# A change to a kernel

A Trainium2 kernel in raw Bass. Each change is traced through the code before it is run; then its result is given, and at the end why.

## The inputs

From the reference program:

~~~python
D_MODEL = 1024
BATCH = 1
SEQ = 256
DEPTH = 2
POOL_GROUPS = 4
POOL_GROUP_DIM = 64
POOL_WINDOWS = (2, 4, 8, 16)
POOL_DIM = POOL_GROUPS * POOL_GROUP_DIM
ATT_HEADS = 8
HEAD_DIM = 64
ATT_DIM = ATT_HEADS * HEAD_DIM
MOBA_BLOCK = 256
MOBA_TOPK = 3
MOBA_Q_CHUNK = 64
ROPE_THETA = 10000.0
SGU_GROUPS = 4
SGU_GROUP_DIM = 64
SGU_DIM = SGU_GROUPS * SGU_GROUP_DIM
SGU_CHUNK = 128
CONV_DIM = 256
CONV_WIDTH = 31
N_BRANCH = 4
FF_DIM = -(-8 * D_MODEL // (3 * 256)) * 256
IN_DIM = POOL_DIM + 3 * ATT_DIM + 2 * SGU_DIM + 2 * CONV_DIM
EPS = 1e-6
NEG = -1e30
kernel_name = 'hybrid_pool_moba_sgu_conv_gated_block'
_drawn_inputs = setup_inputs
def setup_inputs(seed: int = 0) -> dict:
    key = jax.random.key(seed)
    ks = jax.random.split(key, 32)
    L, D = DEPTH, D_MODEL
    def nrm(k, shape, scale):
        return jax.random.normal(k, shape, jnp.float32) * scale
    x = nrm(ks[0], (BATCH, SEQ, D), 1.0)
    positions = (jax.random.randint(ks[1], (BATCH, 1), 0, 1024) + jnp.arange(SEQ)[None, :]).astype(jnp.int32)
    return {
        'x': x,
        'positions': positions,
        'norm_mix_g': 1.0 + nrm(ks[2], (L, D), 0.05),
        'w_in': nrm(ks[3], (L, D, IN_DIM), D ** -0.5),
        'w_gate': nrm(ks[4], (L, D, N_BRANCH * D), D ** -0.5),
        'b_gate': nrm(ks[5], (L, N_BRANCH * D), 0.1),
        'pool_w': nrm(ks[6], (L, POOL_GROUPS, POOL_GROUP_DIM, POOL_GROUP_DIM), POOL_GROUP_DIM ** -0.5),
        'pool_scale': 1.0 + nrm(ks[7], (L, POOL_DIM), 0.1),
        'sgu_norm_g': 1.0 + nrm(ks[8], (L, SGU_DIM), 0.05),
        'sgu_norm_b': nrm(ks[9], (L, SGU_DIM), 0.02),
        'sgu_w': nrm(ks[10], (L, SGU_GROUPS, SGU_CHUNK, SGU_CHUNK), SGU_CHUNK ** -0.5),
        'sgu_b': 1.0 + nrm(ks[11], (L, SGU_GROUPS, SGU_CHUNK), 0.1),
        'conv_w': nrm(ks[12], (L, CONV_WIDTH, CONV_DIM), CONV_WIDTH ** -0.5),
        'conv_b': nrm(ks[13], (L, CONV_DIM), 0.02),
        'conv_norm_g': 1.0 + nrm(ks[14], (L, CONV_DIM), 0.05),
        'conv_norm_b': nrm(ks[15], (L, CONV_DIM), 0.02),
        'w_proj_a': nrm(ks[16], (L, POOL_DIM, D), POOL_DIM ** -0.5),
        'w_proj_b': nrm(ks[17], (L, ATT_DIM, D), ATT_DIM ** -0.5),
        'w_proj_c': nrm(ks[18], (L, SGU_DIM, D), SGU_DIM ** -0.5),
        'w_proj_d': nrm(ks[19], (L, CONV_DIM, D), CONV_DIM ** -0.5),
        'w_o': nrm(ks[20], (L, D, D), D ** -0.5),
        'norm_ffn_g': 1.0 + nrm(ks[21], (L, D), 0.05),
        'w_ffn_in': nrm(ks[22], (L, D, 2 * FF_DIM), D ** -0.5),
        'w_ffn_out': nrm(ks[23], (L, FF_DIM, D), FF_DIM ** -0.5),
        'final_norm_g': 1.0 + nrm(ks[24], (D,), 0.05),
    }
def setup_inputs(seed=0):
    import zlib
    import numpy as np
    out = dict(_drawn_inputs(seed))
    spreads = {}
    factors = {'sgu_norm_g': 3.877,
     'sgu_norm_b': 8.0,
     'conv_b': 3.351,
     'conv_norm_b': 6.914,
     'conv_norm_g': 3.013}
    for name, (base, spread) in spreads.items():
        noise = np.random.default_rng([zlib.crc32(name.encode()), seed]).standard_normal(out[name].shape)
        drawn = base * np.exp(spread * noise) if base else spread * noise
        out[name] = __import__('jax').numpy.asarray(drawn.astype(out[name].dtype))
    for name, factor in factors.items():
        out[name] = (out[name] * factor).astype(out[name].dtype)
    return out
~~~

## The kernel

This version passes the check below. Parts that the changes do not touch are left out, as marked.

~~~python
from contextlib import ExitStack
import numpy as np
import concourse.bass as bass
from concourse import mybir
ALU = mybir.AluOpType
ACT = mybir.ActivationFunctionType
AX = mybir.AxisListType
F32 = mybir.dt.float32
F32R = mybir.dt.float32r
BF16 = mybir.dt.bfloat16
I32 = mybir.dt.int32
P = 128
# ... lines 13 to 18 left out
RING = 3
UC = 256
# ... lines 21 to 28 left out
U_PROJ_B = U_PROJ_A + 2
U_PROJ_D = U_PROJ_A + 4
U_GATE_D = U_PROJ_A + 5
U_WO = U_GATE_D + 4
U_FFN = U_WO + 4
FF_STEPS = 11
UNITS = U_FFN + 3 * FF_STEPS
USES = UNITS // RING
FF_ITERS = 4
U_LOOP = U_FFN + 2
# ... lines 39 to 41 left out
def gate_of(u):
    if U_GATE <= u < U_PROJ_A:
        i, dp = divmod(u - U_GATE, 4)
        return GATE_BRANCH[i], dp
    if U_GATE_D <= u < U_WO:
# ... lines 47 to 61 stand in the diff
ROWS = {"b_gate": (0, 32), "pool_scale": (32, 2), "conv_b": (34, 2), "conv_norm_g": (36, 2),
        "conv_norm_b": (38, 2), "conv_w": (40, 62)}
N_ROWS = 102
DVE_CHAIN_PER_LAYER = 80
POOL_CHAIN_PER_LAYER = 8
PRE_DVE_OUT = 14
def build(nc, T, out, inv_freq, inv_count):
    L, D, IN_DIM = T["w_in"].shape
    S = T["x"].shape[1]
    FF = T["w_ffn_out"].shape[1]
    KT = D // P
# ... lines 73 to 76 left out
    assert FF == FF_STEPS * UC and UNITS % RING == 0 and U_LOOP % RING == 2
    with ExitStack() as ctx:
        def sb(name, shape, dt=F32):
            return ctx.enter_context(nc.sbuf_tensor(name, shape, dt))
        def sem(name):
            return ctx.enter_context(nc.semaphore(name))
        raw = [sb(f"raw{s}", [P, 8 * UC]) for s in range(RING)]
        w_hi = [sb(f"w_hi{s}", [P, 8 * UC], F32R) for s in range(RING)]
# ... lines 85 to 92 stand in the diff
        v_sb = sb("v_sb", [P, TT, 512])
        y_hi = sb("y_hi", [P, 10, S], F32R)
        y_lo = sb("y_lo", [P, 10, S], F32R)
        conv_h = sb("conv_h", [P, 2, 32 + S])
# ... lines 97 to 100 left out
        rms_b = sb("rms_b", [P, 1, S])
# ... lines 102 to 107 left out
        swapped = gates[:, 0:KT, :]
# ... lines 109 to 121 left out
        ff_g, ff_u, ff_a = (qk[:, 2 * i:2 * i + 2, :] for i in range(3))
# ... lines 123 to 136 left out
        causal = sb("causal", [P, P], BF16)
        ident16 = sb("ident16", [P, P], BF16)
# ... lines 139 to 146 left out
        mv = sb("mv", [P, TT, 2])
        mx = sb("mx", [P, 4])
        nmx = sb("nmx", [P, 4])
# ... lines 150 to 156 stand in the diff
        hi_ready = [sem(f"hi_ready{s}") for s in range(RING)]
        lo_ready = [sem(f"lo_ready{s}") for s in range(RING)]
        w_used = [sem(f"w_used{s}") for s in range(RING)]
        bank_free = [sem(f"bank_free{b}") for b in range(8)]
        x_ready = sem("x_ready")
# ... lines 162 to 171 left out
        gate_ready = sem("gate_ready")
        rden_ready = sem("rden_ready")
        pj_done = sem("pj_done")
# ... lines 175 to 180 stand in the diff
        par_done = sem("par_done")
        swap_in = [sem(f"swap_in{i}") for i in range(4)]
        rope_ready = sem("rope_ready")
# ... lines 184 to 225 left out
        def free_at(l, b, what, after=False):
            return l * len(BANKS[b]) + (BANKS[b].index(what) + (2 if after else 1))
        def kview(t):
            return t[:, :].rearrange("p (k n) -> p k n", n=UC)
        def wide(t):
# ... lines 231 to 236 stand in the diff
        pos_i = gates[:, 8, :].bitcast(I32)
        junk = gates[:, 24:32, :].rearrange("p k s -> p (k s)").rearrange("p (h n) -> p h n", h=4)
        block = ctx.enter_context(nc.Block())
        @block.sync
        def _(sp):
            def load(l, slot, use, src, n=UC):
                sp.wait_ge(lo_ready[slot], l * USES + use + 1)
# ... lines 244 to 246 left out
            def swap(l, i):
                sp.wait_ge(bank_free[i], free_at(l, i, f"unit{i}", True))
                sp.sem_inc(swap_claimed, 1)
                src = qk[:, 2 * i:2 * i + 2, :]
# ... lines 251 to 266 left out
            with sp.Fori(0, L) as l:
                for u in range(U_FFN):
                    slot, use = u % RING, u // RING
# ... lines 270 to 298 left out
            sp.wait_ge(x_ready, 8 * L)
# ... lines 300 to 308 left out
        def _(pool):
# ... lines 310 to 371 left out
            with pool.Fori(0, L) as l:
# ... lines 373 to 392 left out
                pool.wait_ge(bank_free[2], free_at(l, 2, "unit6", True))
                conv_taps2(l, 0, POOL_TAPS_FIRST)
                pool.wait_ge(bank_free[2], free_at(l, 2, "unit10", True))
# ... lines 396 to 409 left out
                nc.gpsimd.tensor_tensor(conv_a[:, 1, :], conv_a[:, 1, :], par[:, cb:cb + 1].to_broadcast([P, S]),
                                        ALU.add).then_inc(conv_tap2, 1)
                for i in range(8):
                    dp = i % 4
                    b, which = (4 + dp, "C") if i < 4 else (dp, "B")
                    pool.wait_ge(bank_free[b], free_at(l, b, which, True))
                    m = gates[:, 2 * dp:2 * dp + 2, :].rearrange("p f s -> p (f s)")
                    nc.gpsimd.tensor_tensor(m, m, mtmp[:, i % 2, :], ALU.add).then_inc(madd_done, 1)
            assert n[0] == POOL_CHAIN_PER_LAYER
        @block.scalar
        def _(act):
            act.dma_start(pos_i, T["positions"].to_broadcast([P, S])).then_inc(pos_in, 16)
# ... lines 422 to 431 left out
            for s in range(RING):
                act.sem_inc(w_used[s], 1)
            for b in range(8):
                act.sem_inc(bank_free[b], 1)
            def copy(o, i):
                return nc.scalar.activation(o, i, ACT.Copy)
            def split(l, slot, use):
                act.wait_ge(raw_full[slot], (l * USES + use + 1) * 16)
                act.wait_ge(w_used[slot], l * USES + use + 1)
                copy(w_hi[slot][:, :], raw[slot][:, :]).then_inc(hi_ready[slot], 1)
            def xg_hi(l, n, i):
                act.wait_ge(x_ready, l * 8 + (4 * n + i + 1))
                for f in range(2):
                    k = 2 * i + f
                    last = nc.scalar.activation(act_hi[:, k, :], x_res[:, k, :], ACT.Copy,
                                                scale=gains[:, bass.ds(l * KT + (n * L * KT + k), 1)])
                last.then_inc(act_hi_ready, 1)
            def square(l, n, i):
                act.wait_ge(x_ready, l * 8 + (4 * n + i + 1))
# ... lines 451 to 457 stand in the diff
                act.wait_ge(w_used[u % RING], l * USES + (u // RING + 2))
            def evac(l, u):
                b = u % 4
                if u < 4:
                    unit_done(l, u)
                    copy(qk[:, 2 * u:2 * u + 2, :], low(b)).then_inc(bank_free[b], 1)
# ... lines 464 to 470 left out
                elif u == 8:
                    unit_done(l, u)
                    for t in range(TT):
                        nc.scalar.activation(v_sb[:, t, :], bank[V_BANK[t]][:, :], ACT.Copy, scale=rms_t[:, t:t + 1])\
                            .then_inc(bank_free[V_BANK[t]], 1)
                elif u == 5:
                    act.wait_ge(bank_free[b], free_at(l, b, "unit5", True))
                    nc.scalar.activation(glu_t[:, :, :], glu_t[:, :, :], ACT.Tanh, scale=0.5).then_inc(glu_ready, 1)
                elif u == 9:
                    act.wait_ge(bank_free[b], free_at(l, b, "unit9", True))
                    nc.scalar.activation(zu, zu, ACT.Gelu_apprx_tanh).then_inc(gelu_done, 1)
                elif gate_of(u):
                    branch, dp = gate_of(u)
                    act.wait_ge(bank_free[b], free_at(l, b, f"unit{u}", True))
# ... lines 485 to 489 left out
                    if branch == 3:
                        for i in (2, 3) if dp == 3 else (dp - 1,) if dp else ():
                            act.wait_ge(merged_ready, l * 4 + i + 1)
                            copy(y_hi[:, 2 * i:2 * i + 2, :], gates[:, 2 * i:2 * i + 2, :]).then_inc(act_hi_ready, 1)
                elif U_WO <= u < U_FFN:
                    xg_hi(l, 1, u - U_WO)
            def misc(l, u):
# ... lines 497 to 500 left out
                if u == 4:
# ... lines 502 to 506 left out
                    act.wait_ge(bank_free[6], free_at(l, 6, "par", True))
                if u == 2:
                    rms_copy(l, 0)
                if u == 7:
                    act.wait_ge(wst_done, l + 1)
                    copy(wsT[:, :, :], bank[6][:, :].rearrange("p (g s) -> p g s", g=4)).then_inc(bank_free[6], 1)
                if u in ATT:
                    hp = ATT.index(u)
                    act.wait_ge(nmx_ready, l * HP + hp + 1)
# ... lines 516 to 521 left out
                if u - 1 in ATT:
                    hp = ATT.index(u - 1)
                    act.wait_ge(rden_ready, l * HP + hp + 1)
# ... lines 525 to 530 left out
                if u - 2 in ATT:
                    hp = ATT.index(u - 2)
                    for i in range(2):
                        act.wait_ge(pt_done, l * 2 * HP + 2 * hp + i + 1)
                        copy(probsT[:, i, :], bank[6 + i][:, 0:3 * P]).then_inc(bank_free[6 + i], 1)
                if u - 3 in ATT:
                    hp = ATT.index(u - 3)
                    act.wait_ge(pv_done, l * HP + hp + 1)
                    copy(y_hi[:, 2 + hp, :], bank[6][:, 0:S]).then_inc(yhi_ready, 1)
                if u == 14:
                    act.wait_ge(yc_ready, l + 1)
                    copy(y_hi[:, 6:8, :], yc_f).then_inc(yhi_ready, 1)
                if u == 16:
                    act.wait_ge(pool_done, l + 1)
                    for f in range(2):
                        c = ROWS["pool_scale"][0] + f
                        last = nc.scalar.activation(ya_f[:, f, :], bank[7][:, f * S:(f + 1) * S], ACT.Copy,
                                                    scale=par[:, c:c + 1])
                    last.then_inc(bank_free[7], 1)
                    act.wait_ge(bank_free[7], free_at(l, 7, "pool", True))
                    copy(y_hi[:, 0:2, :], ya_f).then_inc(yhi_ready, 1)
                if u == 22:
                    act.wait_ge(ct2_done, l + 1)
                    for f in range(2):
                        cg, cb = ROWS["conv_norm_g"][0] + f, ROWS["conv_norm_b"][0] + f
                        last = nc.scalar.activation(yd_f[:, f, :], bank[5][:, f * S:(f + 1) * S], ACT.Identity,
                                                    scale=par[:, cg:cg + 1], bias=par[:, cb:cb + 1])
                    last.then_inc(bank_free[5], 1)
                    act.wait_ge(bank_free[5], free_at(l, 5, "cT2", True))
                    nc.scalar.activation(swish_t[:, :, :], yd_f[:, :, :], ACT.Tanh, scale=0.5).then_inc(swish_ready, 1)
                if u == 24:
                    act.wait_ge(yd_ready, l + 1)
# ... lines 563 to 571 stand in the diff
                copy(ff_hi[:, 0 if even else 1, :, :], ff_a).then_inc(ffhi_ready, 1)
            with act.Fori(0, L) as l:
                split(l, 0, 0)
                xg_hi(l, 0, 0)
# ... lines 576 to 583 left out
                for u in range(U_FFN):
                    urgent = u in (U_WO - 1, U_FFN - 1)
                    if not urgent:
                        split(l, (u + 3) % RING, (u + 3) // RING)
                    evac(l, u)
# ... lines 589 to 604 stand in the diff
                        ffn_unit(l, U_LOOP, it * 2 + U_LOOP // RING, it, c)
                for c in range(5):
                    ffn_unit(l, U_TAIL, U_TAIL // RING, FF_ITERS, c)
            for n, h in enumerate((0, 2, 1, 3)):
                act.wait_ge(pre_pe, 2 + n)
                nc.scalar.activation(junk[:, h, :], bank[h][:, :], ACT.Square, accum_out=ssq[:, h:h + 1])\
# ... lines 611 to 616 left out
        def _(pe):
            def mm3(o, whi, wlo, ahi, alo, first, last, skip=False):
                nc.tensor.matmul(o, whi, ahi, start=first, stop=False, skip_group_check=skip)
                nc.tensor.matmul(o, whi, alo, start=False, stop=False, skip_group_check=skip)
                return nc.tensor.matmul(o, wlo, ahi, start=False, stop=last, skip_group_check=skip)
            def weights(l, slot, use):
                pe.wait_ge(lo_ready[slot], l * USES + use + 2)
            def bank_wait(l, b, what):
                pe.wait_ge(bank_free[b], free_at(l, b, what))
            def unit(l, slot, b, a_hi=act_hi, a_lo=act_lo):
                hi, lo = kview(w_hi[slot]), kview(w_lo[slot])
                for f in range(2):
                    fs = slice(f * P, f * P + P)
                    for k in range(KT):
                        last = mm3(low(b)[:, f, :], hi[:, k, fs], lo[:, k, fs], a_hi[:, k, :], a_lo[:, k, :],
                                   k == 0, k == KT - 1)
                last.then_inc(w_used[slot], 1)
            def unit_pair(slot, b, i, a_hi=act_hi, a_lo=act_lo):
                hi, lo = kview(w_hi[slot]), kview(w_lo[slot])
                for f in range(2):
                    fs = slice(f * P, f * P + P)
# ... lines 638 to 641 left out
            def unit_early(slot, b, ready):
                for i in range(KT // 2):
                    pe.wait_ge(act_lo_ready, ready + (i + 1))
                    last = unit_pair(slot, b, i)
                last.then_inc(w_used[slot], 1)
            def unit_natural(slot, b):
                hi, lo = kview(w_hi[slot]), kview(w_lo[slot])
                for t in range(TT):
                    ts = slice(t * P, t * P + P)
                    for k in range(KT):
                        o = low(b)[:, t, :]
                        nc.tensor.matmul(o, act_hi[:, k, ts], hi[:, k, :], start=(k == 0), stop=False)
                        nc.tensor.matmul(o, act_hi[:, k, ts], lo[:, k, :], start=False, stop=False)
                        last = nc.tensor.matmul(o, act_lo[:, k, ts], hi[:, k, :], start=False, stop=(k == KT - 1))
                last.then_inc(w_used[slot], 1)
            def unit_v(slot, half):
                hi, lo = (t[:, :].rearrange("p (k n) -> p k n", n=512) for t in (w_hi[slot], w_lo[slot]))
                for t in range(TT):
                    ts, o = slice(t * P, t * P + P), bank[V_BANK[t]][:, :]
                    for k in range(4):
                        kk = 4 * half + k
                        nc.tensor.matmul(o, act_hi[:, kk, ts], hi[:, k, :], start=(kk == 0), stop=False)
# ... lines 664 to 669 stand in the diff
                    if free is not None:
                        bank_wait(free[0], b0 + dp, free[1])
                    for f in range(2):
                        fs = slice((2 * dp + f) * P, (2 * dp + f + 1) * P)
                        for k in range(2):
                            last = mm3(low(b0 + dp)[:, f, :], hi[:, k, fs], lo[:, k, fs], hi_in[k], lo_in[k],
                                       first and f == 0 and k == 0, last_k and k == 1, skip=True)
                    if done is not None and nth < 3:
# ... lines 678 to 684 stand in the diff
                    last = nc.tensor.matmul(bank[b][:, t:t + 1], sq[:, 0, t * P:t * P + P], ones[:, 0:1],
# ... lines 686 to 692 stand in the diff
                    last = nc.tensor.matmul(bank[b][:, t * P:t * P + P], ones[:, :], diag[:, t, :], start=True, stop=True)
                last.then_inc(rms_done, 1)
            def misc(l, u):
                if u == 4:
                    pe.wait_ge(rows_in, l * (16 * len(ROWS)) + 16 * len(ROWS))
                    bank_wait(l, 6, "par")
                    nc.tensor.transpose(bank[6][:, 0:N_ROWS], rows[:, :], ident[0:N_ROWS, 0:N_ROWS])\
                        .then_inc(par_done, 1)
                if u == 1:
                    norm_stat(l, 0)
                if u == 2:
                    norm_rms(l, 0)
                if u == 7:
                    bank_wait(l, 6, "wsT")
                    pe.wait_ge(tri_ready, l + 1)
                    for g in range(4):
                        last = nc.tensor.transpose(bank[6][:, g * P:(g + 1) * P], ws_nat[:, g, :], ident[:, :])
                    last.then_inc(wst_done, 1)
                if u in ATT:
                    hp = ATT.index(u)
                    if hp == 0:
# ... lines 714 to 728 stand in the diff
                    pe.wait_ge(probs_ready, l * HP + hp + 1)
                    for i in range(2):
                        bank_wait(l, 6 + i, f"PT{hp}")
                        for c in range(3):
                            last = nc.tensor.transpose(bank[6 + i][:, c * P:(c + 1) * P], probs[:, i, c * P:(c + 1) * P],
                                                       ident[:, :])
                        last.then_inc(pt_done, 1)
                if u == 13:
                    bank_wait(l, 7, "F")
                    pe.wait_ge(vn_ready, l + 1)
                    pe.wait_ge(bank_free[6], free_at(l, 6, "wsT", True))
                    for g in range(4):
                        for t in range(TT):
                            c0 = (g // 2) * S + t * P
                            last = nc.tensor.matmul(bank[7][64 * (g % 2):64 * (g % 2) + 64, c0:c0 + P],
                                                    zv[:, t, g * 64:(g + 1) * 64], wsT[:, g, :], start=True, stop=True)
                    last.then_inc(f_done, 1)
                if u - 3 in ATT:
                    hp = ATT.index(u - 3)
                    for i in range(2):
                        pe.wait_ge(bank_free[6 + i], free_at(l, 6 + i, f"PT{hp}", True))
# ... lines 750 to 756 left out
                if u == 16:
                    bank_wait(l, 7, "pool")
                    pe.wait_ge(pooled_ready, l + 1)
                    for f in range(2):
                        last = nc.tensor.matmul(bank[7][:, f * S:(f + 1) * S], pool_w[:, f, :], pooled[:, f, :],
                                                start=True, stop=True)
                    last.then_inc(pool_done, 1)
                if u == 20:
# ... lines 765 to 767 left out
                    for t in range(TT):
                        for f in range(2):
                            last = nc.tensor.transpose(bank[5][:, t * 256 + f * P:t * 256 + (f + 1) * P],
                                                       conv_a[:, f, t * P:(t + 1) * P], ident[:, :])
                    last.then_inc(ct1_done, 1)
                if u == 22:
                    bank_wait(l, 5, "cT2")
                    pe.wait_ge(bank_free[5], free_at(l, 5, "cT1", True))
                    for t in range(TT):
                        for f in range(2):
# ... lines 778 to 787 stand in the diff
                e = 0 if even else 1
                unit_rows(slot, 4, [ff_hi[:, e, k, :] for k in range(2)], [ff_lo[:, e, k, :] for k in range(2)],
                          False, last_unit, done=ydp_done if last_unit else None)
            def proj(l, u):
                which, k0, b0, ready = {U_PROJ_A: ("A", 0, 0, 1), U_PROJ_C: ("C", 6, 4, 1), U_PROJ_B: ("B", 2, 0, 2),
                                        U_PROJ_B + 1: ("B", 4, 0, 2), U_PROJ_D: ("D", 8, 4, 3)}[u]
                pe.wait_ge(ylo_ready, l * 3 + ready)
                first, complete = u != U_PROJ_B + 1, u != U_PROJ_B
                unit_rows(u % RING, b0, [y_hi[:, k0 + k, :] for k in range(2)], [y_lo[:, k0 + k, :] for k in range(2)],
                          first, complete, done=pj_done if complete and which != "D" else None,
                          order=ORDER_A if which == "A" else range(4), free=(l, which) if first else None)
            pe.wait_ge(pre_const, 3)
            pe.wait_ge(gain_in, 16 * 2)
            nc.tensor.transpose(bank[0][:, 0:2 * L * KT], gain_rows[:, :], ident[0:2 * L * KT, 0:2 * L * KT])\
# ... lines 802 to 812 left out
            with pe.Fori(0, L) as l:
                for u in range(U_WO):
                    weights(l, u % RING, u // RING)
                    if u == 7:
                        for t in range(TT):
                            bank_wait(l, V_BANK[t], f"unit{7 + t}")
                    elif u != 8 and (u < U_PROJ_A or u >= U_GATE_D):
                        bank_wait(l, u % 4, f"unit{u}")
# ... lines 821 to 826 left out
                    elif u < U_PROJ_A or u >= U_GATE_D:
                        unit(l, u % RING, u % 4)
# ... lines 829 to 831 left out
                for i in range(2):
                    u = U_WO + i
                    weights(l, u % RING, u // RING)
                    pe.wait_ge(bank_free[i], free_at(l, i, f"unit{U_GATE_D + i}", True))
                    for k in range(2):
                        if i == 0:
                            pe.wait_ge(act_lo_ready, l * 12 + (4 + k + 1))
                        unit_pair(u % RING, i, k, y_hi, y_lo)
                for k in (2, 3):
                    pe.wait_ge(act_lo_ready, l * 12 + (4 + k + 1))
                    for i in range(2):
                        slot = (U_WO + i) % RING
                        last = unit_pair(slot, i, k, y_hi, y_lo)
                        if k == 3:
                            last.then_inc(w_used[slot], 1)
                for i in (2, 3):
                    u = U_WO + i
# ... lines 849 to 870 stand in the diff
                ffn_pair(l, U_TAIL, U_TAIL // RING, FF_ITERS)
                u = UNITS - 1
                ffn_out(l, u % RING, u // RING, True, FF_STEPS - 1, last_unit=True)
            for n, h in enumerate((0, 2, 1, 3)):
                if n % 2 == 0:
                    pe.wait_ge(x_ready, 8 * L + (2 if n == 0 else 4))
                for c in range(4):
                    k = 4 * (h % 2) + c
                    last = nc.tensor.transpose(bank[h][:, c * P:(c + 1) * P], x_res[:, k, (h // 2) * P:(h // 2 + 1) * P],
# ... lines 880 to 882 left out
        def _(dve):
# ... lines 884 to 888 left out
            def link(l, ins):
                if l is None:
# ... lines 891 to 905 left out
            def split(l, slot, use):
                dve.wait_ge(hi_ready[slot], l * USES + use + 1)
                V.tensor_tensor(w_lo[slot][:, :], raw[slot][:, :], w_hi[slot][:, :].bitcast(F32), ALU.subtract)\
                    .then_inc(lo_ready[slot], 1)
            def x_update(l, n, i):
                xv = x_res[:, 2 * i:2 * i + 2, :]
                if n == 0:
                    V.tensor_tensor(xv, low(4 + i), xv, ALU.add).then_inc(x_ready, 1)
                else:
                    V.scalar_tensor_tensor(xv, low(i), 0.5, xv, ALU.mult, ALU.add).then_inc(x_ready, 1)
            def y_wait(l, i):
                if i < 3:
                    dve.wait_ge(ydp_done, l * 3 + (i + 2))
                else:
                    dve.wait_ge(w_used[(UNITS - 1) % RING], l * USES + 1)
            def xg_lo(l, n, i):
                dve.wait_ge(act_hi_ready, l * 12 + (8 * n + i + 1))
                for f in range(2):
                    k = 2 * i + f
                    last = V.scalar_tensor_tensor(act_lo[:, k, :], x_res[:, k, :],
                                                  gains[:, bass.ds(l * KT + (n * L * KT + k), 1)],
                                                  act_hi[:, k, :].bitcast(F32), ALU.mult, ALU.subtract)
                last.then_inc(act_lo_ready, 1)
            def square_sum(l, n, i):
                dve.wait_ge(sq_done, l * 8 + (4 * n + i + 1))
                link(l, V.tensor_tensor(sq[:, 0:2, :], sq[:, 0:2, :], sq[:, 2 * i:2 * i + 2, :], ALU.add))
# ... lines 932 to 938 stand in the diff
                rsqrt(l, rms_t[:, 0:2], st[:, 0:2], st[:, 4:6], ist[:, 0:2])
                for t in range(TT):
                    last = V.tensor_scalar(diag[:, t, :], ident[:, :], rms_t[:, t:t + 1], None, ALU.mult)
                last.then_inc(diag_ready, 1)
            def scaled(out, b, l):
                return V.tensor_tensor(out, low(b), rms_b[:, :, :].to_broadcast([P, 2, S]), ALU.mult)
            def unit_done(l, u):
                dve.wait_ge(w_used[u % RING], l * USES + (u // RING + 2))
# ... lines 947 to 949 left out
            def conv_taps(l, w0, w1):
                for w in range(w0, w1):
                    c = ROWS["conv_w"][0] + 2 * w
                    src = conv_h[:, 0, 32 - (CW - 1) + w:32 - (CW - 1) + w + S]
                    if w == 0:
                        cb = ROWS["conv_b"][0]
                        ins = V.tensor_scalar(conv_a[:, 0, :], src, par[:, c:c + 1], par[:, cb:cb + 1],
                                              ALU.mult, ALU.add)
# ... lines 958 to 962 left out
            def misc(l, u):
                if 3 <= u <= 6:
                    i = u - 3
                    if i == 0:
                        dve.wait_ge(bank_free[6], free_at(l, 6, "R1", True))
# ... lines 968 to 974 left out
                    V.tensor_tensor(dst, dst, r, ALU.add).then_inc(rope_ready, 1)
                if u == 5:
                    unit_done(l, 5)
                    scaled(glu_t[:, :, :], 1, l).then_inc(bank_free[1], 1)
                if u == 6:
# ... lines 980 to 986 left out
                    dve.wait_ge(bank_free[2], free_at(l, 2, "unit6", True))
                if u == 9:
                    unit_done(l, 9)
                    scaled(zu, 1, l).then_inc(bank_free[1], 1)
                if u == 10:
                    unit_done(l, 10)
                    scaled(xa[:, :, PAD:PAD + S], 2, l).then_inc(bank_free[2], 1)
                if gate_of(u):
# ... lines 995 to 997 left out
                    scaled(gates[:, k:k + 2, :], u % 4, l).then_inc(bank_free[u % 4], 1)
                if u == 8:
                    dve.wait_ge(bank_free[0], free_at(l, 0, "unit4", True))
# ... lines 1001 to 1012 left out
                    V.tensor_tensor(zv[:, :, :], zv[:, :, :],
                                    ln_b[:, :].unsqueeze(1).to_broadcast([P, TT, 256]), ALU.add).then_inc(vn_ready, 1)
                if u in ATT:
                    hp = ATT.index(u)
                    for i in range(2):
                        dve.wait_ge(s_done, l * 2 * HP + 2 * hp + i + 1)
# ... lines 1019 to 1021 left out
                    V.tensor_scalar(nmx[:, :], mx[:, :], -SCALE, None, ALU.mult).then_inc(nmx_ready, 1)
                if u - 1 in ATT:
                    hp = ATT.index(u - 1)
                    for i in range(2):
                        dve.wait_ge(bank_free[4 + i], free_at(l, 4 + i, f"S{hp}", True))
                    V.reciprocal(rden[:, :], den[:, :]).then_inc(rden_ready, 1)
                if u == 13:
# ... lines 1029 to 1034 left out
                    dve.wait_ge(bank_free[7], free_at(l, 7, "F", True))
                    dve.wait_ge(gelu_done, l + 1)
                    V.tensor_tensor(yc_f, yc_f, zu[:, :, :], ALU.mult).then_inc(yc_ready, 1)
                if u - 3 in ATT:
                    hp = ATT.index(u - 3)
# ... lines 1040 to 1042 left out
                    if hp == HP - 1:
                        dve.wait_ge(bank_free[6], free_at(l, 6, f"PV{hp}", True))
# ... lines 1045 to 1064 left out
                if u == 23:
                    dve.wait_ge(swish_ready, l + 1)
                    link(l, V.tensor_scalar(swish_t[:, :, :], swish_t[:, :, :], 0.5, 0.5, ALU.mult, ALU.add))
                    V.tensor_tensor(yd_f[:, :, :], yd_f[:, :, :], swish_t[:, :, :], ALU.mult).then_inc(yd_ready, 1)
# ... lines 1069 to 1076 left out
            def merge(l, u):
# ... lines 1078 to 1108 left out
                if U_WO <= u < U_FFN:
# ... lines 1110 to 1119 left out
            def merge_d(l, i):
                b, m, g = 4 + i, gates[:, 2 * i:2 * i + 2, :], gates[:, 3 * KT + 2 * i:3 * KT + 2 * i + 2, :]
                dve.wait_ge(gate_ready, l * 16 + (13 + i))
                gated("D", i, b, g).then_inc(bank_free[b], 1)
                dve.wait_ge(bank_free[b], free_at(l, b, "D", True))
                V.tensor_tensor(m, m, g, ALU.add).then_inc(merged_ready, 1)
            def merged_lo(l, i):
# ... lines 1127 to 1146 stand in the diff
                dve.wait_ge(ffhi_ready, l * FF_STEPS + (j + 1))
                V.tensor_tensor(ff_lo[:, e, :, :], ff_a, ff_hi[:, e, :, :].bitcast(F32), ALU.subtract)\
                    .then_inc(fflo_ready, 1)
            V.memset(x_res[:, :, :], 0.0).then_inc(pre_x0, 1)
            dve.wait_ge(pre_x0, 1)
            dve.wait_ge(pre_pe, 1)
            V.tensor_copy(gains[:, :], bank[0][:, 0:2 * L * KT]).then_inc(gains_ready, 1)
            dve.wait_ge(gains_ready, 1)
            dve.wait_ge(pre_const, 5)
            with dve.Fori(0, L) as l:
# ... lines 1157 to 1166 left out
                split(l, 2, 0)
                for u in range(U_FFN):
                    if u == 1:
# ... lines 1170 to 1182 stand in the diff
                    split(l, (base_u + ahead) % RING, use0 + ((base_u + ahead) // RING - base_u // RING))
# ... lines 1184 to 1192 stand in the diff
                    for c in range(6):
                        ffn_unit(l, U_LOOP, it * 2 + U_LOOP // RING, it, c)
                for c in range(5):
                    ffn_unit(l, U_TAIL, U_TAIL // RING, FF_ITERS, c)
                ffn_lo(l, True, FF_STEPS - 1)
# ... lines 1198 to 1202 left out
            for n, h in enumerate((0, 2)):
                dve.wait_ge(pre_act, 1 + n)
                V.tensor_tensor(o_nat[:, h // 2, 0:512], bank[h][:, :], g_fin[:, 0:512], ALU.mult)
            dve.wait_ge(pre_act, 4)
            link(None, V.tensor_tensor(st[:, 0:2], ssq[:, 0:4:2], ssq[:, 1:4:2], ALU.add))
            link(None, V.tensor_scalar(st[:, 0:2], st[:, 0:2], 1.0 / D, EPS, ALU.mult, ALU.add))
            rsqrt(None, st[:, 2:4], st[:, 0:2], st[:, 4:6], ist[:, 0:2])
            assert pre[0] == PRE_DVE_OUT, pre[0]
            for h in (1, 3):
                V.scalar_tensor_tensor(o_nat[:, h // 2, 512:1024], bank[h][:, :], st[:, 2 + h // 2:3 + h // 2],
                                       g_fin[:, 512:1024], ALU.mult, ALU.mult).then_inc(pre_dve, 1)
# ... lines 1214 to 1216 left out
def kernel(**inputs):
# ... lines 1218 to 1223 left out
    for name in _INS:
        a = _np.ascontiguousarray(inputs[name])
        arrays[f"in_{name}"] = a
        T[name] = nc.dram_tensor(f"in_{name}", a.shape, _mybir.dt.from_np(a.dtype), kind="ExternalInput").ap()
    S = inputs["x"].shape[1]
# ... lines 1229 to 1243 left out
~~~

## The check

Each version is built for the chip and then run in the instruction-level simulator with its race detector on. The run must end, and the outputs must be finite and agree with the reference within bounds. A version can fail by a data race, a semaphore race, a deadlock, NaN or inf, wrong values, a read of memory that it has not written, or a refusal by the build. The simulator fills memory that was never written with NaN and refuses most reads of bytes that still belong to an earlier tile.

## Change 1, to the kernel above

~~~diff
--- before.py
+++ after.py
@@ -47,15 +47,13 @@
         return 3, u - U_GATE_D
     return None
 BANKS = {b: [f"unit{u}" for u in range(U_PROJ_A) if u % 4 == b] + ["A", "B", f"unit{U_GATE_D + b}"] for b in range(4)}
-BANKS[2] += ["stat2"]
-BANKS[3] += ["R2"]
 FFN_FROM = [len(BANKS[b]) for b in range(4)]
-for b in range(4):
-    BANKS[b] += [f"ffn{j}" for j in range(b // 2, FF_STEPS, 2)]
-BANKS[4] = ["S0", "S1", "S2", "S3", "C", "D"]
+for b in (0, 2):
+    BANKS[b] += [f"ffn{j}" for j in range(FF_STEPS)]
+BANKS[4] = ["S0", "S1", "S2", "S3", "C", "D", "stat2"]
 BANKS[5] = ["S0", "S1", "S2", "S3", "cT1", "cT2", "C", "D"]
 BANKS[6] = ["R1", "par", "wsT", "PT0", "PV0", "PT1", "PV1", "PT2", "PV2", "PT3", "PV3", "C", "D"]
-BANKS[7] = ["stat1", "PT0", "F", "PT1", "pool", "PT2", "PT3", "C", "D"]
+BANKS[7] = ["stat1", "PT0", "F", "PT1", "pool", "PT2", "PT3", "C", "D", "R2"]
 ATT = (10, 13, 16, 19)
 TAPS = {7: 5, 9: 3, 10: 1, 11: 3, 12: 4, 13: 1, 14: 3, 15: 3, 16: 2, 17: 3, 18: 3}
 POOL_TAPS_FIRST = 8
@@ -85,8 +83,8 @@
         w_lo = [sb(f"w_lo{s}", [P, 8 * UC], F32R) for s in range(RING)]
         x_res = sb("x_res", [P, KT, S])
         sq = sb("sq", [P, KT, S])
-        act_hi = sb("act_hi", [P, KT, S], F32R)
-        act_lo = sb("act_lo", [P, KT, S], F32R)
+        act2 = sb("act2", [P, KT, 2, S], F32R)
+        act_hi, act_lo = act2[:, :, 0, :], act2[:, :, 1, :]
         gates = sb("gates", [P, 4 * KT, S])
         qk = sb("qk", [P, 8, S])
         conv_a = sb("conv_a", [P, 2, S])
@@ -150,7 +148,8 @@
         den = sb("den", [P, 4])
         rden = sb("rden", [P, 4])
         ssq = sb("ssq", [P, 4])
-        bank = [ctx.enter_context(nc.psum_tensor(f"bank{b}", [P, 512], F32)) for b in range(8)]
+        banks = ctx.enter_context(nc.psum_tensor("bank", [P, 8, 512], F32))
+        bank = [banks[:, b, :] for b in range(8)]
         raw_full = [sem(f"raw_full{s}") for s in range(RING)]
         raw_claimed = sem("raw_claimed")
         swap_claimed = sem("swap_claimed")
@@ -175,6 +174,10 @@
         ydp_done = sem("ydp_done")
         swish_ready = sem("swish_ready")
         silu_done = sem("silu_done")
+        half_done = sem("half_done")
+        corr_copied = sem("corr_copied")
+        ffg_ready = sem("ffg_ready")
+        ffs_ready = sem("ffs_ready")
         ffa_ready = sem("ffa_ready")
         act_hi_ready = sem("act_hi_ready")
         act_lo_ready = sem("act_lo_ready")
@@ -231,6 +234,10 @@
             return t[:, :].rearrange("p (k n) -> p k n", n=D)
         def low(b):
             return bank[b][:, :].rearrange("p (f s) -> p f s", f=2)
+        def main(b):
+            return banks[:, b:b + 2, 0:S]
+        def corr(b):
+            return banks[:, b:b + 2, S:2 * S]
         x_nat = gates[:, 0:8, :].rearrange("p k s -> p (k s)").rearrange("p (t d) -> p t d", t=TT)
         g_fin = gates[:, 8:12, :].rearrange("p k s -> p (k s)")
         o_nat = gates[:, 16:24, :].rearrange("p k s -> p (k s)").rearrange("p (t d) -> p t d", t=TT)
@@ -451,7 +458,7 @@
                 nc.scalar.activation(sq[:, 2 * i:2 * i + 2, :], x_res[:, 2 * i:2 * i + 2, :], ACT.Square)\
                     .then_inc(sq_done, 1)
             def rms_copy(l, n):
-                b, what = (6, "R1") if n == 0 else (3, "R2")
+                b, what = (6, "R1") if n == 0 else (7, "R2")
                 act.wait_ge(rms_done, l * 2 + (n + 1))
                 copy(rms_b[:, 0, :], bank[b][:, 0:S]).then_inc(bank_free[b], 1)
             def unit_done(l, u):
@@ -563,9 +570,16 @@
                     copy(y_hi[:, 8:10, :], yd_f[:, :, :]).then_inc(yhi_ready, 1)
                 if U_WO <= u < U_FFN:
                     square(l, 1, u - U_WO)
-            def ffn_silu(l, even, it):
-                b = 0 if even else 2
-                act.wait_ge(bank_free[b], l * len(BANKS[b]) + (it + (FFN_FROM[b] + (3 if even else 2))))
+            def ffn_corr(l, slot, use, j, up, first=False):
+                if not first:
+                    act.wait_ge(ffa_ready, l * FF_STEPS + j)
+                o, c = (ff_u, corr(2)) if up else (ff_g, corr(0))
+                act.wait_ge(half_done, l * 2 * FF_STEPS + (2 * j + (2 if up else 1)))
+                copy(o[:, 0, :], c[:, 0, :])
+                act.wait_ge(w_used[slot], l * USES + (use + 2))
+                copy(o[:, 1, :], c[:, 1, :]).then_inc(corr_copied, 1)
+            def ffn_silu(l, j):
+                act.wait_ge(ffg_ready, l * FF_STEPS + (j + 1))
                 nc.scalar.activation(ff_g, ff_g, ACT.Silu).then_inc(silu_done, 1)
             def ffn_hi(l, even, j):
                 act.wait_ge(ffa_ready, l * FF_STEPS + (j + 1))
@@ -589,16 +603,21 @@
                     misc(l, u)
                     if urgent:
                         split(l, (u + 3) % RING, (u + 3) // RING)
+                ffn_corr(l, U_FFN % RING, U_FFN // RING, 0, False, True)
                 split(l, (U_FFN + 3) % RING, (U_FFN + 3) // RING)
                 rms_copy(l, 1)
-                ffn_silu(l, True, -1)
+                ffn_silu(l, 0)
+                ffn_corr(l, (U_FFN + 1) % RING, (U_FFN + 1) // RING, 0, True, True)
                 ffn_hi(l, True, 0)
                 def ffn_unit(l, base_u, use0, it, c):
                     ahead = c + 2
                     split(l, (base_u + ahead) % RING, use0 + ((base_u + ahead) // RING - base_u // RING))
+                    use, slot = use0 + ((base_u + c) // RING - base_u // RING), (base_u + c) % RING
                     if c % 3 == 0:
-                        ffn_silu(l, c == 3, it)
+                        ffn_corr(l, slot, use, it * 2 + (c // 3 + 1), False)
+                        ffn_silu(l, it * 2 + (c // 3 + 1))
                     elif c % 3 == 1:
+                        ffn_corr(l, slot, use, it * 2 + (c // 3 + 1), True)
                         ffn_hi(l, c == 4, it * 2 + (c // 3 + 1))
                 with act.Fori(0, FF_ITERS) as it:
                     for c in range(6):
@@ -664,6 +683,14 @@
                         nc.tensor.matmul(o, act_hi[:, kk, ts], lo[:, k, :], start=False, stop=False)
                         last = nc.tensor.matmul(o, act_lo[:, kk, ts], hi[:, k, :], start=False, stop=(kk == KT - 1))
                 last.then_inc(w_used[slot], 1)
+            def ffn_half(slot, b, f, ks):
+                hi, lo, fs = kview(w_hi[slot]), kview(w_lo[slot]), slice(f * P, f * P + P)
+                for k in ks:
+                    nc.tensor.matmul(bank[b + f], hi[:, k, fs], act2[:, k, :, :].rearrange("p h s -> p (h s)"),
+                                     start=(k == 0), stop=False, skip_group_check=True)
+                    last = nc.tensor.matmul(main(b)[:, f, :], lo[:, k, fs], act_hi[:, k, :], start=False,
+                                            stop=(k == KT - 1), skip_group_check=True)
+                return last
             def unit_rows(slot, b0, hi_in, lo_in, first, last_k, done=None, order=range(4), free=None):
                 hi, lo = wide(w_hi[slot]), wide(w_lo[slot])
                 for nth, dp in enumerate(order):
@@ -678,7 +705,7 @@
                         last.then_inc(done, 1)
                 last.then_inc(w_used[slot], 1)
             def norm_stat(l, n):
-                b, what = (7, "stat1") if n == 0 else (2, "stat2")
+                b, what = (7, "stat1") if n == 0 else (4, "stat2")
                 bank_wait(l, b, what)
                 pe.wait_ge(ssum_ready, l * 2 + (n + 1))
                 for t in range(TT):
@@ -686,7 +713,7 @@
                                             start=True, stop=True)
                 last.then_inc(stat_done, 1)
             def norm_rms(l, n):
-                b, what = (6, "R1") if n == 0 else (3, "R2")
+                b, what = (6, "R1") if n == 0 else (7, "R2")
                 bank_wait(l, b, what)
                 pe.wait_ge(diag_ready, l * 2 + (n + 1))
                 for t in range(TT):
@@ -714,15 +741,17 @@
                         pe.wait_ge(rope_ready, l * 4 + 4)
                     for i in range(2):
                         bank_wait(l, 4 + i, f"S{hp}")
+                        nc.tensor.matmul(bank[4 + i][:, 0:P], ident16[:, :], causal[:, :], start=True, stop=False,
+                                         skip_group_check=True)
+                        nc.tensor.matmul(bank[4 + i][:, 2 * P:3 * P], ident16[:, :], causal[:, :], start=False,
+                                         stop=False, skip_group_check=True)
+                    for i in range(2):
                         h = slice(64 * i, 64 * i + 64)
-                        s_bank = bank[4 + i]
-                        nc.tensor.matmul(s_bank[:, 0:P], ident16[:, :], causal[:, :], start=True, stop=False,
-                                         skip_group_check=True)
-                        nc.tensor.matmul(s_bank[:, 2 * P:3 * P], ident16[:, :], causal[:, :], start=False, stop=False,
-                                         skip_group_check=True)
-                        nc.tensor.matmul(s_bank[:, 0:P], qk[h, hp, 0:P], qk[h, 4 + hp, 0:P], start=False, stop=False,
-                                         skip_group_check=True)
-                        nc.tensor.matmul(s_bank[:, P:3 * P], qk[h, hp, P:2 * P], qk[h, 4 + hp, :],
+                        nc.tensor.matmul(bank[4 + i][:, 0:P], qk[h, hp, 0:P], qk[h, 4 + hp, 0:P], start=False,
+                                         stop=False, skip_group_check=True)
+                    for i in range(2):
+                        h = slice(64 * i, 64 * i + 64)
+                        nc.tensor.matmul(bank[4 + i][:, P:3 * P], qk[h, hp, P:2 * P], qk[h, 4 + hp, :],
                                          start=False, stop=True, skip_group_check=True).then_inc(s_done, 1)
                 if u - 2 in ATT:
                     hp = ATT.index(u - 2)
@@ -778,10 +807,11 @@
                             last = nc.tensor.transpose(bank[5][:, f * S + t * P:f * S + (t + 1) * P],
                                                        conv_n[:, t, f * P:(f + 1) * P], ident[:, :])
                     last.then_inc(ct2_done, 1)
-            def ffn_in(l, slot, use, b, it):
+            def ffn_in(l, slot, use, b, j):
                 weights(l, slot, use)
-                pe.wait_ge(bank_free[b], l * len(BANKS[b]) + (it + (FFN_FROM[b] + 1)))
-                unit(l, slot, b)
+                pe.wait_ge(bank_free[b], l * len(BANKS[b]) + (j + (FFN_FROM[b] + 1)))
+                ffn_half(slot, b, 0, range(KT)).then_inc(half_done, 1)
+                ffn_half(slot, b, 1, range(KT)).then_inc(w_used[slot], 1)
             def ffn_out(l, slot, use, even, j, last_unit=False):
                 weights(l, slot, use)
                 pe.wait_ge(fflo_ready, l * FF_STEPS + (j + 1))
@@ -849,22 +879,33 @@
                     weights(l, u % RING, u // RING)
                     pe.wait_ge(bank_free[i], free_at(l, i, f"unit{U_GATE_D + i}", True))
                     unit(l, u % RING, i, y_hi, y_lo)
+                slot = U_FFN % RING
                 pe.wait_ge(x_ready, l * 8 + 6)
-                weights(l, U_FFN % RING, U_FFN // RING)
-                unit_early(U_FFN % RING, 0, l * 12 + 8)
-                norm_stat(l, 1)
-                ffn_in(l, (U_FFN + 1) % RING, (U_FFN + 1) // RING, 1, 0)
+                weights(l, slot, U_FFN // RING)
+                for i in range(KT // 2):
+                    pe.wait_ge(act_lo_ready, l * 12 + (8 + i + 1))
+                    if i == 3:
+                        norm_stat(l, 1)
+                    for f in range(2):
+                        last = ffn_half(slot, 0, f, (2 * i, 2 * i + 1))
+                        if f == 0 and i == 3:
+                            last.then_inc(half_done, 1)
+                last.then_inc(w_used[slot], 1)
+                slot = (U_FFN + 1) % RING
+                pe.wait_ge(x_ready, l * 8 + 8)
+                weights(l, slot, (U_FFN + 1) // RING)
+                ffn_half(slot, 2, 0, range(KT)).then_inc(half_done, 1)
                 norm_rms(l, 1)
+                ffn_half(slot, 2, 1, range(KT)).then_inc(w_used[slot], 1)
                 for b in range(4, 8):
-                    pe.wait_ge(bank_free[b], free_at(l, b, "D", True))
+                    pe.wait_ge(bank_free[b], free_at(l, b, {4: "stat2", 7: "R2"}.get(b, "D"), True))
                     nc.tensor.matmul(bank[b][:, 0:1], zeros[:, 0:P], zeros[:, 0:1], start=True, stop=False,
                                      skip_group_check=True)
                 def ffn_pair(l, c, use0, it):
                     for h in range(2):
-                        b = 0 if h else 2
                         uses = [use0 + ((c + 3 * h + i) // RING - c // RING) for i in range(3)]
-                        ffn_in(l, (c + 3 * h) % RING, uses[0], b, it + h)
-                        ffn_in(l, (c + 3 * h + 1) % RING, uses[1], b + 1, it + h)
+                        ffn_in(l, (c + 3 * h) % RING, uses[0], 0, it * 2 + (h + 1))
+                        ffn_in(l, (c + 3 * h + 1) % RING, uses[1], 2, it * 2 + (h + 1))
                         ffn_out(l, (c + 3 * h + 2) % RING, uses[2], h == 0, it * 2 + h)
                 with pe.Fori(0, FF_ITERS) as it:
                     ffn_pair(l, U_LOOP, it * 2 + U_LOOP // RING, it)
@@ -932,7 +973,7 @@
                 if i == 3:
                     V.tensor_tensor(sq[:, 0, :], sq[:, 0, :], sq[:, 1, :], ALU.add).then_inc(ssum_ready, 1)
             def norm_scale(l, n):
-                b, what = (7, "stat1") if n == 0 else (2, "stat2")
+                b, what = (7, "stat1") if n == 0 else (4, "stat2")
                 dve.wait_ge(stat_done, l * 2 + (n + 1))
                 V.tensor_scalar(st[:, 0:2], bank[b][:, 0:2], 1.0 / D, EPS, ALU.mult, ALU.add).then_inc(bank_free[b], 1)
                 dve.wait_ge(bank_free[b], free_at(l, b, what, True))
@@ -1127,20 +1168,22 @@
                 dve.wait_ge(act_hi_ready, l * 12 + (4 + i + 1))
                 V.tensor_tensor(y_lo[:, 2 * i:2 * i + 2, :], gates[:, 2 * i:2 * i + 2, :],
                                 y_hi[:, 2 * i:2 * i + 2, :].bitcast(F32), ALU.subtract).then_inc(act_lo_ready, 1)
-            def ffn_gate(l, slot, use, even, j):
-                b = 0 if even else 2
-                if j is not None:
-                    dve.wait_ge(ffa_ready, l * FF_STEPS + j)
+            def ffn_gate(l, slot, use, j):
                 dve.wait_ge(w_used[slot], l * USES + (use + 2))
-                scaled(ff_g, b, l).then_inc(bank_free[b], 1)
-            def ffn_up(l, slot, use, even, j, it):
-                b = 1 if even else 3
+                dve.wait_ge(corr_copied, l * 2 * FF_STEPS + (2 * j + 1))
+                V.tensor_tensor(ff_g, ff_g, main(0), ALU.add).then_inc(bank_free[0], 1)
+                dve.wait_ge(bank_free[0], l * len(BANKS[0]) + (j + (FFN_FROM[0] + 2)))
+                V.tensor_tensor(ff_g, ff_g, rms_b[:, :, :].to_broadcast([P, 2, S]), ALU.mult).then_inc(ffg_ready, 1)
+            def ffn_up(l, slot, use, j, first=False):
+                dve.wait_ge(silu_done, l * FF_STEPS + (j + 1))
+                V.tensor_tensor(ff_g, ff_g, rms_b[:, :, :].to_broadcast([P, 2, S]), ALU.mult).then_inc(ffs_ready, 1)
                 dve.wait_ge(w_used[slot], l * USES + (use + 2))
-                scaled(ff_u, b, l).then_inc(bank_free[b], 1)
-                if j is not None:
+                dve.wait_ge(corr_copied, l * 2 * FF_STEPS + (2 * j + 2))
+                V.tensor_tensor(ff_u, ff_u, main(2), ALU.add).then_inc(bank_free[2], 1)
+                if not first:
                     dve.wait_ge(fflo_ready, l * FF_STEPS + j)
-                dve.wait_ge(bank_free[b], l * len(BANKS[b]) + (it + (FFN_FROM[b] + (3 if even else 2))))
-                dve.wait_ge(silu_done, l * FF_STEPS + (1 if j is None else j + 1))
+                dve.wait_ge(ffs_ready, l * FF_STEPS + (j + 1))
+                dve.wait_ge(bank_free[2], l * len(BANKS[2]) + (j + (FFN_FROM[2] + 2)))
                 V.tensor_tensor(ff_a, ff_g, ff_u, ALU.mult).then_inc(ffa_ready, 1)
             def ffn_lo(l, even, j):
                 e = 0 if even else 1
@@ -1170,13 +1213,14 @@
                         norm_scale(l, 0)
                     misc(l, u)
                     merge(l, u)
+                    if u == U_FFN - 1:
+                        norm_scale(l, 1)
                     if not U_GATE_D <= u < U_WO - 1:
                         split(l, (u + 3) % RING, (u + 3) // RING)
-                norm_scale(l, 1)
                 split(l, (U_FFN + 3) % RING, (U_FFN + 3) // RING)
-                dve.wait_ge(bank_free[3], free_at(l, 3, "R2", True))
-                ffn_gate(l, U_FFN % RING, U_FFN // RING, True, None)
-                ffn_up(l, (U_FFN + 1) % RING, (U_FFN + 1) // RING, True, None, -1)
+                dve.wait_ge(bank_free[7], free_at(l, 7, "R2", True))
+                ffn_gate(l, U_FFN % RING, U_FFN // RING, 0)
+                ffn_up(l, (U_FFN + 1) % RING, (U_FFN + 1) // RING, 0, True)
                 ffn_lo(l, True, 0)
                 def ffn_unit(l, base_u, use0, it, c):
                     ahead = c + 2
@@ -1184,9 +1228,9 @@
                     use, slot = use0 + ((base_u + c) // RING - base_u // RING), (base_u + c) % RING
                     j = it * 2 + (c // 3 + 1)
                     if c % 3 == 0:
-                        ffn_gate(l, slot, use, c == 3, j)
+                        ffn_gate(l, slot, use, j)
                     if c % 3 == 1:
-                        ffn_up(l, slot, use, c == 4, j, it)
+                        ffn_up(l, slot, use, j)
                     if c % 3 == 2:
                         ffn_lo(l, c == 5, j)
                 with dve.Fori(0, FF_ITERS) as it:
~~~

### Trace

1. Hunks in order.
 - `BANKS`: `stat2` moves to bank 4, `R2` to bank 7; the eleven `ffn` entries go to banks 0 and 2 only.
 - `act_hi`, `act_lo` become interleaved views of `act2` [P, 8, 2, S].
 - One PSUM tensor `banks` [P, 8, 512], with `bank[b]` views.
 - New semaphores `half_done`, `corr_copied`, `ffg_ready`, `ffs_ready`; views `main`, `corr`.
 - ScalarE: `rms_copy` bank; `ffn_corr`; `ffn_silu` rewritten; prologue and `ffn_unit`.
 - TensorE: `ffn_half`, `norm_stat`/`norm_rms` banks, score order, `ffn_in`, prologue, `ffn_pair`.
 - VectorE: `norm_scale` bank and place, `ffn_gate`, `ffn_up`, callers.

2. Do the `bank_free` totals still match? Bank 0 starts at 1. After its FFN_FROM[0] releases in layer 0 it is 1+FFN_FROM; `ffn_gate` j adds one. `ffn_in` waits for `j + (FFN_FROM[b] + 1)`: for j=1 this is the value after gate 0's release. The self-wait `j + (FFN_FROM[0] + 2)` is the value after its own release. j runs 0, then 1..8 in the loop, then 9 and 10: eleven entries, equal to the list. Bank 2 is the same through `ffn_up`. Bank 4 gains one release (`norm_scale`) and bank 7 one (`rms_copy`); banks 2 and 3 lose those. Counts agree.

3. Banks 1 and 3 now carry FFN data with no `bank_free` entry. Who protects them? Entering FFN, bank 1 held W_O unit 1, which `x_update(l,1,1)` reads; `pe.wait_ge(x_ready, l * 8 + 6)` covers banks 0 and 1. Banks 2 and 3 need update 3, and `pe.wait_ge(x_ready, l * 8 + 8)` precedes their first `ffn_half`. Within FFN, bank 1 is read by the same instruction that releases bank 0. Leaving FFN, `bank_wait(l+1, 1, "unit1")` is already met, but TensorE first runs `ffn_out` for j=10, which waits `fflo_ready` of 11, and VectorE issues that after gate 10 and up 10. The gap is closed by that wait.

4. What does a half contain? For k=0 the 512-wide matmul with `start=True` clears the bank's bits and writes hi·hi in columns 0–255 and hi·lo in 256–511. `lo`·`act_hi` then adds to columns 0–255, whose bits are set. The Trainium skill's PSUM page says the start clears the whole bank on the written quadrants; only one start occurs per bank per j, so neither half loses its sum. Output is 512 fp32, one bank; the moving operand is 512 wide, legal. `main(b)[:, f, :]` is bank b+f, columns 0–255, as needed. All three products are summed once.

5. Does the early unit interleave safely? For i=0..3 it runs f=0 with k=2i,2i+1 in bank 0, then f=1 in bank 1. `start` is true only at k=0. `norm_stat` at i=3 writes bank 4. `half_done` fires after bank 0's k=7, while only bank 1 remains. Fine.

6. Can ScalarE collide with TensorE in a bank? `copy(o[:, 0, :], c[:, 0, :])` waits `half_done` of 2j+1 (gate) or 2j+2 (up); increments come gate, up, gate, up. TensorE is then in bank b+1 or later. The second copy, from b+1, waits `w_used` on the last matmul. TensorE next goes to the other pair or to banks 4–7. Its return to bank 0 needs gate j's release, after `corr_copied`. VectorE reads `main` only after both copies. The collision rule by bank in the same page is respected at each overlap.

7. Are the SBUF reuses ordered? ScalarE now writes `ff_g` first. For j≥1, `ffa_ready` ≥ j means the previous product has read `ff_g` and `ff_u`. For j=0 there is no such wait; `ff_g` is `qk[:, 0:2]`. `half_done` of this layer follows `act_lo_ready` l*12+12, so VectorE's earlier work and the score matmuls (`s_done`, consumed before) are finished. `ff_a` keeps its `fflo_ready` guard after the first. Each VectorE read-after-write in `ffn_gate` and `ffn_up` has a wait: `bank_free[0]`, `silu_done`, `ffs_ready`, `bank_free[2]`.

8. Is the arithmetic unchanged? g = raw·rms before Silu; `ff_g` is then multiplied by rms again, and `ff_u` stays raw. The product is silu(g)·rms·u, the old value. `rms_b` is ready since `free_at(l, 7, "R2", True)` is waited for first.

9. Does the prologue circulate? TensorE: bank 0/1 unit with `norm_stat`; half of up 0; `norm_rms`; second half; zero matmuls. VectorE: `norm_scale` after `merge` at the last u, then split of U_FFN+2, split of U_FFN+3, wait R2. ScalarE: split of U_FFN+2, gate correction, split of U_FFN+3, `rms_copy`, `ffn_silu`, up correction. `norm_scale` needs `stat_done`, which needs U_FFN's weights, split at u=U_FFN-3. TensorE's U_FFN+1 weights were split at U_FFN-2, before `norm_scale`. `rms_copy` needs `norm_rms`, which needs `diag_ready` only. No cycle. The hidden lines of `merge` must finish `ssum_ready` by then; the old `norm_scale` directly followed that iteration with only a split between, so nothing else could.

10. Does the loop circulate? At it=0, c=0: ScalarE splits base+2, copies gate 1, waits `ffg_ready`; VectorE splits base+2, does gate 1. c=1: split base+3, up 1, `ffn_hi`. TensorE's order is gate 1, up 1, out 0, with `fflo_ready` 1 from the prologue. A middle trip, it=2: j=5 and 6, corrections at `half_done` 11 to 14. The tail gives j=9, 10 for c=0, 3. `silu_done` is reached before `ffn_up`, whose corrections follow on ScalarE without depending on it. No cycle appears.

11. Banks 4 and 7 before the zero matmuls: the waits are `stat2` and `R2` after, so the statistics are read before clearing. `norm_stat` and `norm_rms` themselves wait for `D`. Closed.

12. Scores: do the interleaved row tiles share a bank? Head 0 writes bank 4 and head 1 bank 5. Each bank has one start, the causal write; columns P:2P have clear bits and overwrite. The skill's tensor-engine page says matmuls complete in program order, so `s_done` 1 still means bank 4. The bank-5 wait moves earlier but depends on bank 5's own preceding release.

13. Operands: `act_hi[:, k, :]` is a contiguous 256-run and bitcasts equally; `main` spans two banks by element steps in one partition. Hidden aliases of `act_hi` (lines 109 to 121 are left out) cannot be judged. Register arithmetic `2 * j` depends on the builder and is likewise undecided.

14. No fault follows from the printed lines. The riskiest access is FFN data in banks 1 and 3 without their own releases, closed by the `x_ready` waits on entry, the paired release inside, and `fflo_ready` on exit. The forecast is a pass, with residual risk in unseen lines.

Verdict before the run: it passes the check (chance of passing: 83 in 100).

### Result

The version passed the check. It also gave the right result on a Trainium2 chip.

## Why change 1 passed

A near version failed with a data race:

~~~text
PsumBankConflict: PSUM bank conflict (core 0): Activation READ(bank) and the earlier PE WRITE(bank) both use PSUM bank 0, partitions 0-31, and nothing orders them: the earlier instruction is PE instruction #1828 and engine Activation is only synchronized with PE instructions through #1826.
Prior Instruction I-3969 :  PE Matmult out=[dt.float32@bank_set:[[4096, 128], [1, 256]]] in=[dt.float32r@act2_set+3584:[[4096, 128], [1, 256]], dt.float32r@w_lo0_set+1792:[[2048, 128], [1, 128]]] start_tensor_calc=False stop_tensor_calc=True tile_size=(128, 128) tile_position=(0, 0) 
[cut]
~~~

From that version to this one (the hunks that bear on the fault; one other is left out):

~~~diff
--- before.py
+++ after.py
@@ -571,9 +571,12 @@
                 if U_WO <= u < U_FFN:
                     square(l, 1, u - U_WO)
-            def ffn_corr(l, j, up, first=False):
+            def ffn_corr(l, slot, use, j, up, first=False):
                 if not first:
                     act.wait_ge(ffa_ready, l * FF_STEPS + j)
-                act.wait_ge(corr_done, l * 2 * FF_STEPS + (2 * j + (2 if up else 1)))
-                copy(ff_u if up else ff_g, corr(2 if up else 0)).then_inc(corr_copied, 1)
+                o, c = (ff_u, corr(2)) if up else (ff_g, corr(0))
+                act.wait_ge(half_done, l * 2 * FF_STEPS + (2 * j + (2 if up else 1)))
+                copy(o[:, 0, :], c[:, 0, :])
+                act.wait_ge(w_used[slot], l * USES + (use + 2))
+                copy(o[:, 1, :], c[:, 1, :]).then_inc(corr_copied, 1)
             def ffn_silu(l, j):
                 act.wait_ge(ffg_ready, l * FF_STEPS + (j + 1))
@@ -601,18 +604,19 @@
                     if urgent:
                         split(l, (u + 3) % RING, (u + 3) // RING)
-                ffn_corr(l, 0, False, True)
+                ffn_corr(l, U_FFN % RING, U_FFN // RING, 0, False, True)
                 split(l, (U_FFN + 3) % RING, (U_FFN + 3) // RING)
                 rms_copy(l, 1)
                 ffn_silu(l, 0)
-                ffn_corr(l, 0, True, True)
+                ffn_corr(l, (U_FFN + 1) % RING, (U_FFN + 1) // RING, 0, True, True)
                 ffn_hi(l, True, 0)
                 def ffn_unit(l, base_u, use0, it, c):
                     ahead = c + 2
                     split(l, (base_u + ahead) % RING, use0 + ((base_u + ahead) // RING - base_u // RING))
+                    use, slot = use0 + ((base_u + c) // RING - base_u // RING), (base_u + c) % RING
                     if c % 3 == 0:
-                        ffn_corr(l, it * 2 + (c // 3 + 1), False)
+                        ffn_corr(l, slot, use, it * 2 + (c // 3 + 1), False)
                         ffn_silu(l, it * 2 + (c // 3 + 1))
                     elif c % 3 == 1:
-                        ffn_corr(l, it * 2 + (c // 3 + 1), True)
+                        ffn_corr(l, slot, use, it * 2 + (c // 3 + 1), True)
                         ffn_hi(l, c == 4, it * 2 + (c // 3 + 1))
                 with act.Fori(0, FF_ITERS) as it:
@@ -680,13 +684,9 @@
                         last = nc.tensor.matmul(o, act_lo[:, kk, ts], hi[:, k, :], start=False, stop=(kk == KT - 1))
                 last.then_inc(w_used[slot], 1)
-            def ffn_cross(slot, b, f, ks):
-                hi, fs = kview(w_hi[slot]), slice(f * P, f * P + P)
+            def ffn_half(slot, b, f, ks):
+                hi, lo, fs = kview(w_hi[slot]), kview(w_lo[slot]), slice(f * P, f * P + P)
                 for k in ks:
-                    last = nc.tensor.matmul(bank[b + f], hi[:, k, fs], act2[:, k, :, :].rearrange("p h s -> p (h s)"),
-                                            start=(k == 0), stop=False, skip_group_check=True)
-                return last
-            def ffn_rest(slot, b, f, ks):
-                lo, fs = kview(w_lo[slot]), slice(f * P, f * P + P)
-                for k in ks:
+                    nc.tensor.matmul(bank[b + f], hi[:, k, fs], act2[:, k, :, :].rearrange("p h s -> p (h s)"),
+                                     start=(k == 0), stop=False, skip_group_check=True)
                     last = nc.tensor.matmul(main(b)[:, f, :], lo[:, k, fs], act_hi[:, k, :], start=False,
                                             stop=(k == KT - 1), skip_group_check=True)
@@ -811,8 +811,6 @@
                 weights(l, slot, use)
                 pe.wait_ge(bank_free[b], l * len(BANKS[b]) + (j + (FFN_FROM[b] + 1)))
-                ffn_cross(slot, b, 0, range(KT))
-                ffn_rest(slot, b, 0, range(KT))
-                ffn_cross(slot, b, 1, range(KT)).then_inc(corr_done, 1)
-                ffn_rest(slot, b, 1, range(KT)).then_inc(w_used[slot], 1)
+                ffn_half(slot, b, 0, range(KT)).then_inc(half_done, 1)
+                ffn_half(slot, b, 1, range(KT)).then_inc(w_used[slot], 1)
             def ffn_out(l, slot, use, even, j, last_unit=False):
                 weights(l, slot, use)
@@ -890,18 +888,14 @@
                         norm_stat(l, 1)
                     for f in range(2):
-                        last = ffn_cross(slot, 0, f, (2 * i, 2 * i + 1))
-                    if i == 3:
-                        last.then_inc(corr_done, 1)
-                    for f in range(2):
-                        last = ffn_rest(slot, 0, f, (2 * i, 2 * i + 1))
+                        last = ffn_half(slot, 0, f, (2 * i, 2 * i + 1))
+                        if f == 0 and i == 3:
+                            last.then_inc(half_done, 1)
                 last.then_inc(w_used[slot], 1)
                 slot = (U_FFN + 1) % RING
                 pe.wait_ge(x_ready, l * 8 + 8)
                 weights(l, slot, (U_FFN + 1) // RING)
-                ffn_cross(slot, 2, 0, range(KT))
-                ffn_rest(slot, 2, 0, range(KT))
+                ffn_half(slot, 2, 0, range(KT)).then_inc(half_done, 1)
                 norm_rms(l, 1)
-                ffn_cross(slot, 2, 1, range(KT)).then_inc(corr_done, 1)
-                ffn_rest(slot, 2, 1, range(KT)).then_inc(w_used[slot], 1)
+                ffn_half(slot, 2, 1, range(KT)).then_inc(w_used[slot], 1)
                 for b in range(4, 8):
                     pe.wait_ge(bank_free[b], free_at(l, b, {4: "stat2", 7: "R2"}.get(b, "D"), True))
~~~

The place most open to failure is ScalarE copying `corr(b)` out of a bank whose columns 0–255 TensorE may still be accumulating. The Trainium skill's PSUM page says two engines must be kept apart by bank and quadrant, not by address, so disjoint columns do not help.

Here `ffn_half` issues both matmuls of every k for one bank, and `half_done` rides on the last of bank b+0: `ffn_half(slot, b, 0, range(KT)).then_inc(half_done, 1)`. ScalarE copies bank b after that. It copies bank b+1 only after `act.wait_ge(w_used[slot], l * USES + (use + 2))`, which the last matmul of f=1 increments.

In the near version `corr_done` followed the `ffn_cross` matmuls, while `ffn_rest` still had to write `main(b)`, and one `copy(ff_u if up else ff_g, corr(2 if up else 0))` read both banks. The message shows this in bank 0: a ScalarE read is synchronized only through PE #1826, while PE #1828 writes 256 columns from `w_lo0` with `stop_tensor_calc=True`. Offset 3584 in `act2` is k=7, so this is the closing f=0 `ffn_rest` matmul, likely that of the early prologue, where `corr_done` precedes all of that trip's `ffn_rest`. The message names both sides of the bank; the prologue as the site is an inference.

The trace in hindsight. The forecast was right. Step 6 decided it: `half_done` for bank b, `w_used` for bank b+1, judged by bank.

Step 9 orders the prologue correctly: VectorE's loop splits u+3, so U_FFN+1 is split at u=U_FFN-2, where `not U_GATE_D <= u < U_WO - 1` holds. Its words "which needs `diag_ready` only" are too narrow: `norm_rms` also runs `bank_wait(l, b, what)` on bank 7, as step 11 says, and on TensorE it follows the first half of up 0 with that half's waits. The conclusion that there is no cycle still stands.

Steps 9 and 13 rested partly on left-out lines (`merge`, aliases of `act_hi`, register arithmetic). The pass settles these for this build; the chip's result was right as well.

To carry over. When a change lets another engine read part of a PSUM bank early, check that the awaited increment follows the last matmul into that bank, whichever columns it writes.
